# A change to a kernel

A Trainium2 kernel in raw Bass. Each change is traced through the code before it is run; then its result is given, and at the end why.

## The inputs

From the reference program:

~~~python
D_MODEL = 1024
BATCH = 1
SEQ = 512
DEPTH = 2
N_MIXERS = 2
N_MLA_LAYERS = (DEPTH + N_MIXERS - 1) // N_MIXERS
N_RNN_LAYERS = DEPTH // N_MIXERS
N_HEADS = 16
Q_LORA = 384
KV_LORA = 256
QK_NOPE = 64
QK_ROPE = 32
QK_HEAD = QK_NOPE + QK_ROPE
V_HEAD = 64
ROPE_THETA = 10000.0
Q_BLOCK = 128
D_RNN = D_MODEL
RNN_BLOCKS = 4
RNN_BW = D_RNN // RNN_BLOCKS
CONV_W = 4
LRU_C = 8.0
N_EXPERTS = 32
N_GROUPS = 8
EXPERTS_PER_GROUP = N_EXPERTS // N_GROUPS
TOP_K = 2
D_EXPERT = 512
MOE_BLOCK = 128
EPS = 1e-6
kernel_name = "hybrid_mla_rglru_grouped_moe_adaln"
~~~

The reference program's inputs, by name, type and shape:

~~~text
x: float32 [1, 512, 1024]
c: float32 [1, 1024]
positions: int32 [1, 512]
norm_mix: float32 [2, 1024]
norm_ffn: float32 [2, 1024]
w_ada: float32 [2, 1024, 6144]
b_ada: float32 [2, 6144]
mla_w_in: float32 [1, 1024, 672]
mla_q_a_norm: float32 [1, 384]
mla_kv_a_norm: float32 [1, 256]
mla_w_q_b: float32 [1, 384, 1536]
mla_w_kv_b: float32 [1, 256, 2048]
mla_q_norm: float32 [1, 96]
mla_k_norm: float32 [1, 96]
mla_w_o: float32 [1, 1024, 1024]
rnn_w_in: float32 [1, 1024, 2048]
rnn_conv_w: float32 [1, 4, 1024]
rnn_conv_b: float32 [1, 1024]
rnn_lam_f: float32 [1, 1024]
rnn_w_rf: float32 [1, 4, 256, 256]
rnn_b_rf: float32 [1, 1024]
rnn_w_if: float32 [1, 4, 256, 256]
rnn_b_if: float32 [1, 1024]
rnn_lam_b: float32 [1, 1024]
rnn_w_rb: float32 [1, 4, 256, 256]
rnn_b_rb: float32 [1, 1024]
rnn_w_ib: float32 [1, 4, 256, 256]
rnn_b_ib: float32 [1, 1024]
rnn_w_o: float32 [1, 1024, 1024]
w_router: float32 [1024, 32]
router_bias: float32 [32]
moe_w_gu: float32 [2, 32, 1024, 1024]
moe_w_dn: float32 [2, 32, 512, 1024]
~~~

## The kernel

This version passes the check below. Parts that the changes do not touch are left out, as marked.

~~~python
from contextlib import ExitStack
import numpy as np
import concourse.bass as bass
from concourse import mybir
P = 128
F32 = mybir.dt.float32
I32 = mybir.dt.int32
ALU = mybir.AluOpType
ACT = mybir.ActivationFunctionType
AX = mybir.AxisListType
D = 1024
SEQ = 512
KT = D // P
TT = SEQ // P
# ... lines 15 to 71 left out
VROW = {}
# ... lines 73 to 80 left out
STAGES = {}
# ... lines 82 to 84 left out
    STAGES[name] = len(OWNER)
# ... lines 86 to 119 left out
_stage("norm2", "AD" * 4)
_stage("xb0", "DD")
for _b in range(NBLK):
    _stage(f"gate_r{_b}", "AA")
    if _b < NBLK - 1:
        _stage(f"xb{_b + 1}", "DD")
# ... lines 126 to 129 left out
def before_in_bank(g):
    return max((n for n in range(g) if BANK[n] == BANK[g]), default=-1)
# ... lines 132 to 134 left out
def trunk(nc, x, c, positions, norm_mix, norm_ffn, w_ada, b_ada, mla_w_in, mla_q_a_norm, mla_kv_a_norm,
# ... lines 136 to 139 left out
    with ctx:
# ... lines 141 to 152 left out
        x_tok = sb("x_tok", [P, TT, D])
        gate_bc = sb("gate_bc", [P, 2, D])
        ident = sb("ident", [P, P])
        ones = sb("ones", [P, P])
        before = sb("before", [P, P])
# ... lines 158 to 172 left out
        ss = sb("ss", [P, TT])
        std = sb("std", [P, TT])
        rstd = sb("rstd", [P, TT])
        eps = sb("eps", [P, 1])
# ... lines 177 to 270 left out
        xn_rnn = view(arena, 10240, TT, D)
# ... lines 272 to 306 left out
        acc1 = acc1 + [acc1_last]
        xn_moe = view(arena, 12288, TT, D)
        xg = view(arena, 12288, 2, D)
        xgT = view(arena, 14336, 2, KT, P)
        yo = view(arena, 16384, 4, QD)
        hsil = view(arena, 17408, 2, QF)
        hmid = view(arena, 17664, 2, QF)
        hmidT = view(arena, 17920, 2, P)
        y_pair = [view(t, 0, 2, 2 * D) for t in ring_dn]
        lam_c = sb("lam_c", [P, 2, KT])
        first_s = sb("first_s", [P, 4])
        S = {}
        for name in (
                "x_in", "c_in", "rows_in", "misc_in", "brow_in", "pool_const", "mrow_set", "mrow_in", "c_ready", "ada_in0", "ada_in1",
                "ada_in2", "ada_in3", "cols_made", "ffn_in", "more_pe", "more_pool",
                "ada_used", "unit", "a_free", "d_free", "dve_order", "act_order", "pool_order", "pool_step", "cols_set",
                "mod_ready", "resid_ready", "ss_ready", "rstd_ready", "xn_ready", "w_in_in", "w_qb_in", "w_kvb_in",
# ... lines 324 to 330 stand in the diff
                "stage_in2", "stage_used", "acc1_zero", "acc1_bias", "y_in0", "y_in1", "y_in2", "y_in3", "ov_done", "out_done",
                "wx_in", "wg_in", "wr_in", "xc_ready", "gz_ready", "gs_ready", "gelu_ready", "t_ready", "rc_ready", "st_ready",
                "y_ready", "lam_abs", "lam_exp"):
            S[name] = ctx.enter_context(nc.semaphore(name))
        OV = [{n: ctx.enter_context(nc.semaphore(f"more{l}_{n}")) for n in (
            "w_in", "idx", "gathered", "xT_made", "xT_ready", "gu_done", "sil", "hmid", "hmidT",
            "dn_done", "yo", "scattered")} for l in range(2)]
        block = ctx.enter_context(nc.Block())
        def bank(g):
            return ps[:, BANK[g], :]
        def chunk(u, k):
            return slice(k, D, KT) if u else slice(k * P, (k + 1) * P)
        def counts(value):
            return not (isinstance(value, int) and value <= 0)
        def emptied(g):
            who, n = evacuated(g)
            return S["a_free" if who == "A" else "d_free"], n
        def last_of(name, count):
            return {OWNER[g]: g for g in range(STAGES[name], STAGES[name] + count)}.values()
# ... lines 350 to 353 left out
            def then(ins):
                n[0] += 1
                ins.then_inc(S[name], 1)
                eng.wait_ge(S[name], n[0])
# ... lines 358 to 360 left out
        NORM_XN = (xn_mla, xn_moe, xn_rnn, xn_moe)
# ... lines 362 to 385 left out
        def _(sp):
# ... lines 387 to 395 left out
            sp.dma_start(x_tok[:, :, :], x[0].rearrange("(i p) d -> p i d", p=P)).then_inc(S["x_in"], 16)
# ... lines 397 to 420 left out
            for l in range(2):
                if l == 0:
# ... lines 423 to 438 left out
                    sp.wait_ge(S["cond_saved"], 16 * TILES)
                    sp.dma_start(GU[2].rearrange("p k n -> p (k n)"), gu_rows(l, 2)).then_inc(S["gu_in2"], 16)
                    sp.dma_start(DN[2].rearrange("p k n -> p (k n)"), dn_rows(l, 2)).then_inc(S["dn_in2"], 16)
                else:
                    sp.dma_start(w_o, rnn_w_o[0].rearrange("(k p) n -> p k n", p=P)).then_inc(S["w_o_in"], 16)
                    for b in range(1, NBLK):
                        sp.wait_ge(S["unit"], STAGES[f"xb{b - 1}"] + 2)
# ... lines 446 to 466 left out
                sp.wait_ge(S["order_ready"], l + 1)
# ... lines 468 to 493 left out
            for i in range(TT):
                sp.wait_ge(S["resid_ready"], 3 * TT + i + 1)
                sp.dma_start(out_rows[i], x_tok[:, i, :]).then_inc(S["out_done"], 16)
            sp.wait_ge(S["out_done"], 16 * TT)
        @block.gpsimd
        def _(pool):
# ... lines 500 to 502 left out
            then(g.memset(ident[:, :], 0.0))
            then(g.memset(ones[:, :], 1.0))
            then(g.memset(pick[:, :, :], 0.0))
            then(g.affine_select(out=ident[:, :], in_=ident[:, :], compare_op=ALU.not_equal, fill=1.0, base=0,
# ... lines 507 to 529 left out
            g.memset(eps[:, :], EPS).then_inc(S["pool_const"], 1)
# ... lines 531 to 555 left out
            for l in range(2):
# ... lines 557 to 566 left out
                pool.wait_ge(S["xn_saved"], 16 * TT * (l + 1))
# ... lines 568 to 622 left out
        def _(pe):
            mm, tr = nc.tensor.matmul, nc.tensor.transpose
# ... lines 625 to 629 left out
            tr(bank(g)[:, 0:NVROW], vrows[:, :], ident[0:NVROW, 0:NVROW]).then_inc(S["unit"], 1)
            tr(bank(g + 1)[:, 0:48], brows[:, :], ident[0:48, 0:48]).then_inc(S["unit"], 1)
            tr(bank(g + 2)[:, 0:7], mrows[:, :], ident[0:7, 0:7]).then_inc(S["unit"], 1)
            def sum_columns(g, acc, dst0, u):
                for k in range(KT):
                    last = mm(bank(g)[:, dst0 + k:dst0 + k + 1], acc[:, chunk(u, k)], ones[:, 0:1],
# ... lines 636 to 643 left out
            def norm_transposes(u, ks=range(KT)):
                xn = NORM_XN[u]
                for k in ks:
                    g = STAGES[f"norm{u}"] + k
                    if before_in_bank(g) >= 0:
                        pe.wait_ge(*emptied(before_in_bank(g)))
                    for i in range(TT):
                        if k == 0:
                            pe.wait_ge(S["xn_ready"], 4 * u + i + 1)
                        last = tr(bank(g)[:, i * P:(i + 1) * P], xn[:, i, chunk(u, k)], ident[:, :])
                    last.then_inc(S["unit"], 1)
            def shift_logits(l):
                g = STAGES[f"shift{l}"]
                pe.wait_ge(*emptied(before_in_bank(g)))
                pe.wait_ge(S["route_ready"], l + 1)
                mm(bank(g)[:, 0:NE], ones[:, :], shift_sum, start=True, stop=True).then_inc(S["unit"], 1)
            def tile_transposed(l, i):
                pe.wait_ge(S["resid_ready"], 8 * l + i + 1)
                for part in range(2):
                    g = STAGES[f"tile{l}_{i}"] + part
                    pe.wait_ge(*emptied(before_in_bank(g)))
                    for k in range(4):
                        last = tr(bank(g)[:, k * P:(k + 1) * P], x_tok[:, i, chunk(1, 4 * part + k)], ident[:, :])
                    last.then_inc(S["unit"], 1)
            def tile_logits(l, i):
                g = STAGES[f"logits{l}_{i // (TT - 1)}"]
                if i in (0, TT - 1):
                    pe.wait_ge(*emptied(before_in_bank(g)))
                for part in range(2):
                    pe.wait_ge(*emptied(STAGES[f"tile{l}_{i}"] + part))
# ... lines 674 to 678 left out
            def route_beside(l, n):
# ... lines 680 to 685 left out
                if n == 2 * TT - 1:
                    tile_logits(l, TT - 2).then_inc(S["unit"], 1)
                    tile_transposed(l, TT - 1)
                    tile_logits(l, TT - 1).then_inc(S["unit"], 1)
                    g = STAGES[f"fold{l}"]
                    pe.wait_ge(*emptied(before_in_bank(g)))
                    for i in range(TT):
                        if i in (0, TT - 1):
                            pe.wait_ge(*emptied(STAGES[f"logits{l}_{i // (TT - 1)}"]))
# ... lines 695 to 697 left out
            def project_out(l, src):
                for i in range(TT):
                    for hf in range(2):
                        g = STAGES[f"proj{l}_{2 * i + hf}"]
                        pe.wait_ge(*emptied(before_in_bank(g)))
# ... lines 703 to 707 left out
            for last_unit in last_of("setup", 3):
                pe.wait_ge(*emptied(last_unit))
            pe.wait_ge(S["ada_used"], 2)
            sum_columns(2, gate_bc[:, 0, :], 0, 0)
            norm_transposes(0, range(KT - 1))
# ... lines 713 to 715 left out
            norm_transposes(0, range(KT - 1, KT))
            pe.wait_ge(S["w_in_in"], 16)
            def lat_tile(i):
                for hf, width in enumerate((HALF, LAT - HALF)):
                    g = STAGES[f"lat{i}"] + hf
                    pe.wait_ge(*emptied(before_in_bank(g)))
                    for k in range(KT):
                        if i == 0 and hf == 0:
                            pe.wait_ge(*emptied(STAGES["norm0"] + k))
# ... lines 725 to 727 left out
            def lat_transposes(i):
                for last_unit in last_of(f"lat{i}", 2):
                    pe.wait_ge(*emptied(last_unit))
                for part, chunks in enumerate((range(0, 3), range(3, 5))):
                    g = STAGES[f"latT{i}"] + part
                    pe.wait_ge(*emptied(before_in_bank(g)))
                    for n, ch in enumerate(chunks):
                        last = tr(bank(g)[:, n * P:(n + 1) * P], lat[:, i, ch * P:(ch + 1) * P], ident[:, :])
                    last.then_inc(S["unit"], 1)
            def q_tile(i):
                pe.wait_ge(*emptied(STAGES[f"latT{i}"]))
                for n in range(3):
                    g = STAGES[f"q{i}"] + n
                    pe.wait_ge(*emptied(before_in_bank(g)))
# ... lines 742 to 751 left out
            for n in range(2):
                g = STAGES["ffncols0"] + n
                pe.wait_ge(*emptied(before_in_bank(g)))
# ... lines 755 to 763 left out
            pe.wait_ge(*emptied(STAGES[f"latT{TT - 1}"] + 1))
            for n in range(4):
                for i in range(TT):
                    g = STAGES["kv"] + 4 * n + i
                    pe.wait_ge(*emptied(before_in_bank(g)))
# ... lines 769 to 772 left out
            for n in range(4):
                g = STAGES["gate0"] + n
                if before_in_bank(g) >= 0:
                    pe.wait_ge(*emptied(before_in_bank(g)))
                pe.wait_ge(S["ada_used"], 2 * (n // 2 + 5))
                sum_rows(g, gate_bc[:, n // 2, :], n // 2, n % 2).then_inc(S["unit"], 1)
            for last_unit in last_of("kv", 16):
                pe.wait_ge(*emptied(last_unit))
            for last_unit in last_of("gate0", 4):
                pe.wait_ge(*emptied(last_unit))
            def head_transposes(h):
# ... lines 784 to 788 left out
                for b, src in ((0, qn), (1, kn)):
                    for i in range(TT):
                        last = tr(ps[0:QK, b, i * P:(i + 1) * P], src[:, i, :], ident[:, :])
# ... lines 792 to 803 left out
            def pair_spread(it):
                pe.wait_ge(S["rrec_ready"], 2 * it)
                for qt in range(TT):
                    for hb in range(2):
                        last = mm(ps[hb * VH:(hb + 1) * VH, 0, qt * P:(qt + 1) * P],
                                  rrec[:, hb * TT + qt:hb * TT + qt + 1].to_broadcast([P, VH]), ident[:, :],
                                  start=True, stop=True)
                last.then_inc(S["spread_done"], 1)
            def head_step(it, p, last_pair=False, tail=False):
# ... lines 813 to 833 left out
                if not (isinstance(s, int) and (s < 3 or s >= NSTEP + 3)):
# ... lines 835 to 840 left out
                    for kt in range(TT):
                        last = tr(ps[:, 6, kt * P:(kt + 1) * P], probs[(p - 3) % 4][:, kt * P:(kt + 1) * P], ident[:, :])
# ... lines 843 to 850 left out
                head_step(H // 2 - 1, p, last_pair=True)
            for p in range(4):
                head_step(H // 2, p, tail=True)
            pe.wait_ge(S["o_done"], H // 2)
            pe.wait_ge(S["w_o_in"], 16)
            project_out(0, oT)
            def conditioning_rows():
                pe.wait_ge(S["stage_used"], 6 * KT)
                for n in range(3):
                    g = STAGES["cond1"] + n
                    pe.wait_ge(*emptied(before_in_bank(g)))
                    for s_ in range(TILES):
                        ch, hf = divmod(TILES * n + s_, 2)
                        last = mm(bank(g)[s_ * ROWS:(s_ + 1) * ROWS, :], ones[:, 0:ROWS],
                                  acc1[ch][:, hf * HALF:(hf + 1) * HALF], start=True, stop=True)
                    last.then_inc(S["unit"], 1)
# ... lines 867 to 875 stand in the diff
                            g = STAGES[f"{name}{b}"] + m
# ... lines 877 to 882 stand in the diff
                    channels("xb", 0, w_xb, "wx_in")
                    for b in range(NBLK):
                        channels("gate_r", b, w_gt, "wg_in")
                        if b < NBLK - 1:
                            channels("xb", b + 1, w_xb, "wx_in")
                        pe.wait_ge(S["wr_in"], 64 * (b + 1))
                        pe.wait_ge(S["xc_ready"], b + 1)
                        for n in range(8):
                            mat, m = divmod(n, 2)
                            g = STAGES[f"rg{b}"] + n
                            if before_in_bank(g) >= 0:
                                pe.wait_ge(*emptied(before_in_bank(g)))
                            for k in range(2):
                                last = mm(bank(g), w_rg[:, 2 * mat + k, m * P:(m + 1) * P], xc_[b % 2][:, k, :],
                                          start=(k == 0), stop=(k == 1))
                            last.then_inc(S["unit"], 1)
# ... lines 899 to 901 left out
                    for ks in (range(ready), range(ready, KT)):
                        if ks[0]:
                            pe.wait_ge(S["y_ready"], NBLK)
                        for n in range(2 * TT):
                            i, hf = divmod(n, 2)
                            g = STAGES[f"proj1_{n}"]
                            if ks[0] == 0:
                                pe.wait_ge(*emptied(before_in_bank(g)))
# ... lines 910 to 915 left out
                pe.wait_ge(S["chosen_ready"], l + 1)
                g = STAGES[f"rank{l}"]
                for n in range(2):
                    pe.wait_ge(*emptied(before_in_bank(g + n)))
# ... lines 920 to 923 left out
                pe.wait_ge(S["pre_ready"], l + 1)
                mm(bank(g)[:, 0:NE], ones[:, :], chosen_sums[:, 3, 0:NE], start=True, stop=True).then_inc(S["unit"], 1)
                mm(later, ones[:, :], chosen_sums[:, 0:TT - 1, 0:NE], start=False, stop=True).then_inc(S["unit"], 1)
                for n in range(2):
                    pe.wait_ge(*emptied(STAGES[f"logits{l}_{n}"]))
                pe.wait_ge(S["hot01_ready"], TT * (l + 1))
                for k in range(KT):
                    for i in range(TT):
                        last = mm(ps[:, k // 4, (k % 4) * P:(k % 4 + 1) * P], x_tok[:, i, chunk(1, k)], hot01[:, i, :],
                                  start=(i == 0), stop=(i == TT - 1))
                last.then_inc(S["xT_made"], 1)
                def slots_products():
                    g = STAGES[f"slots{l}"]
                    for n in range(2):
                        pe.wait_ge(*emptied(before_in_bank(g + n)))
                    for n in range(2 * TT):
                        pe.wait_ge(S["hot_ready"], 2 * TT * l + n + 1)
# ... lines 941 to 943 left out
                    pe.wait_ge(S["hot_wt_ready"], l + 1)
# ... lines 945 to 948 left out
                pe.wait_ge(*emptied(STAGES[f"fold{l}"]))
                pe.wait_ge(*emptied(STAGES[f"rank{l}"]))
                if l == 0:
                    for last_unit in last_of("cond1", 3):
                        pe.wait_ge(*emptied(last_unit))
                base = NB * l
                def rows_transposed(t):
# ... lines 956 to 959 left out
                    for k in range(KT):
                        last = tr(ps[:, k // 4, (k % 4) * P:(k % 4 + 1) * P], xg[:, t % 2, chunk(1, k)],
                                  ident[:, :])
# ... lines 963 to 987 left out
                def more_blocks():
# ... lines 989 to 991 left out
                    with pe.Fori(0, MAX_EXTRA // GROUP) as group:
                        with pe.If(n_more > group * GROUP):
                            with pe.Fori(group * GROUP, group * GROUP + GROUP) as u:
                                pe.wait_ge(o["gathered"], u * 16 + 16)
                                for k in range(KT):
                                    last = tr(ps[:, k // 4, (k % 4) * P:(k % 4 + 1) * P], xg[:, MORE_SET, chunk(1, k)], ident[:, :])
# ... lines 998 to 1037 left out
        def _(act):
# ... lines 1039 to 1066 left out
            def rms_stats(u):
                xn = NORM_XN[u]
                for i in range(TT):
                    if u == 0:
                        act.wait_ge(S["x_in"], 16)
                    else:
                        act.wait_ge(S["resid_ready"], 4 * (u - 1) + i + 1)
                    last = A(xn[:, i, :], x_tok[:, i, :], ACT.Square, accum_out=ss[:, i:i + 1])
                then(last)
                A(std[:, :], ss[:, :], ACT.Sqrt, bias=eps[:, :], scale=1.0 / D).then_inc(S["ss_ready"], 1)
            def modulated(u):
                act.wait_ge(S["mod_ready"], u + 1)
                for k, g in mine(f"norm{u}", KT, "A"):
                    act.wait_ge(S["unit"], g + 1)
                    A(hT[:, k, :], bank(g), ACT.Identity, scale=scale_col[:, u, k:k + 1],
                      bias=shift_col[:, u, k:k + 1]).then_inc(S["a_free"], 1)
            rms_stats(0)
            act.wait_ge(S["rstd_ready"], 1)
            for i in range(TT):
                A(xn_mla[:, i, :], x_tok[:, i, :], ACT.Copy, scale=rstd[:, i:i + 1]).then_inc(S["xn_ready"], 1)
            modulated(0)
            def latT_out(i):
                g = STAGES[f"latT{i}"]
                act.wait_ge(S["unit"], g + 1)
                for ch in range(3):
                    last = A(latT[:, ch, i * P:(i + 1) * P], bank(g)[:, ch * P:(ch + 1) * P], ACT.Copy,
                             scale=mcols[:, ch:ch + 1])
                last.then_inc(S["a_free"], 1)
            def head_squares(n, out, in_):
                if counts(n - 1):
                    act.wait_ge(S["sq_used"], n - 1)
                A(out, in_, ACT.Square).then_inc(S["sq_ready"], 1)
            def q_tile_out(i):
                act.wait_ge(S["lat_scaled"], i + 1)
                g = STAGES[f"q{i}"]
                for n in range(3):
                    act.wait_ge(S["unit"], g + n + 1)
                    A(q_flat[:, (3 * i + n) * HALF:(3 * i + n + 1) * HALF], bank(g + n), ACT.Copy,
                      scale=lat_r[:, 0, i:i + 1]).then_inc(S["a_free"], 1)
                act.wait_ge(S["a_free"], evacuated(g + 2)[1])
                head_squares(i, sq_tmp[:, i % 2, :], q_flat[:, i * H * QK:(i + 1) * H * QK])
            for i in range(TT):
                g = STAGES[f"lat{i}"]
                act.wait_ge(S["unit"], g + 1)
                A(lat[:, i, 0:HALF], bank(g), ACT.Copy).then_inc(S["a_free"], 1)
                act.wait_ge(*emptied(g))
                act.wait_ge(*emptied(g + 1))
                then(A(lat_sq_tmp, lat[:, i, 0:QL], ACT.Square, accum_out=lat_ss[:, 0, i:i + 1]))
                then(A(lat_sq_tmp[:, 0:KVL], lat[:, i, QL:QL + KVL], ACT.Square, accum_out=lat_ss[:, 1, i:i + 1]))
                A(lat_r[:, 0, i:i + 1], lat_ss[:, 0, i:i + 1], ACT.Sqrt, bias=eps[:, :], scale=1.0 / QL)
                A(lat_r[:, 1, i:i + 1], lat_ss[:, 1, i:i + 1], ACT.Sqrt, bias=eps[:, :], scale=1.0 / KVL
# ... lines 1118 to 1120 left out
                if i == 1:
# ... lines 1122 to 1124 left out
                    A(lam_t[:, 1, :], lam_t[:, 0, :], ACT.Exp, scale=-1.0).then_inc(S["lam_exp"], 1)
# ... lines 1126 to 1129 left out
            def rk_std(n):
                act.wait_ge(S["qk_var"], n + 2)
                A(rk[:, :, 4 * n:4 * n + 4], rk[:, :, 4 * n:4 * n + 4], ACT.Sqrt, bias=eps[:, :], scale=1.0 / QK
                  ).then_inc(S["qk_std"], 1)
            for n in range(4):
                for i in range(TT):
                    g = STAGES["kv"] + 4 * n + i
                    act.wait_ge(S["unit"], g + 1)
                    A(kv_tok[:, i, 4 * n:4 * n + 4, :].rearrange("p h d -> p (h d)"), bank(g), ACT.Copy,
                      scale=lat_r[:, 1, i:i + 1]).then_inc(S["a_free"], 1)
# ... lines 1140 to 1142 left out
                if n == 0:
                    act.wait_ge(S["qk_var"], 1)
                    A(rq, rq, ACT.Sqrt, bias=eps[:, :], scale=1.0 / QK).then_inc(S["qk_std"], 1)
# ... lines 1146 to 1148 left out
            def q_out(h, hb):
                act.wait_ge(S["qkT_made"], h + 1)
                A(qT[0:QK, hb, :], ps[0:QK, 0, :], ACT.Copy, scale=q_gain[0:QK, :]).then_inc(S["qT_ready"], 1)
            def head_step(it, p, last_pair=False, tail=False):
                s = it * 8 + p
                if p % 2 == 1 and not (isinstance(s, int) and (s < 3 or s >= NSTEP + 3)):
# ... lines 1155 to 1158 left out
                    A(probsT[:, hb, :, qt * P:(qt + 1) * P], ps[:, 6, :].rearrange("p (a b) -> p a b", a=TT), ACT.Copy
                      ).then_inc(S["pT_a"], 1)
                if not tail:
# ... lines 1162 to 1168 left out
                    A(probs[p % 4], ps[:, 2 + p % 4, :], ACT.Exp, bias=nmax[:, p % 4:p % 4 + 1],
                      accum_out=rsum[:, p:p + 1]).then_inc(S["p_ready"], 1)
                if p == (3 if tail else 4) and counts(it):
                    act.wait_ge(S["spread_done"], it)
                    A(oT[:, at(it - 1), :].rearrange("p o q -> p (o q)"), ps[:, 0, :], ACT.Copy).then_inc(S["spread_out"], 1)
                if p % 4 == 2 and not tail and not (last_pair and p == 6):
                    q_out(it * 2 + p // 4 + 1, (p // 4 + 1) % 2)
            act.wait_ge(S["cols_set"], 1)
            q_out(0, 0)
            for p in range(8):
                head_step(0, p)
            with act.Fori(1, H // 2 - 1) as it:
                for p in range(8):
                    head_step(it, p)
            for p in range(8):
                head_step(H // 2 - 1, p, last_pair=True)
            for p in range(4):
# ... lines 1186 to 1192 stand in the diff
                            act.wait_ge(S["y_ready"], b - 1)
                        for m, g in mine(f"gate_r{b}", 2, "A"):
                            act.wait_ge(S["unit"], g + 1)
                            A(gate_[b % 2][:, m, :], bank(g), ACT.Copy).then_inc(S["a_free"], 1)
                        act.wait_ge(S["gz_ready"], b + 1)
                        A(gtmp, gtmp, ACT.Sigmoid, scale=GELU_SCALE).then_inc(S["gs_ready"], 1)
                        if counts(b):
                            act.wait_ge(S["y_ready"], b)
                        for n in range(8):
                            mat, m = divmod(n, 2)
                            g = STAGES[f"rg{b}"] + n
                            act.wait_ge(S["unit"], g + 1)
                            col = VROW[("b_rf", "b_if", "b_rb", "b_ib")[mat]] + 2 * b + m
                            dst = (r_s, i_s)[mat % 2][:, (mat // 2) * 2 + m, :]
                            last = A(dst, bank(g), ACT.Sigmoid, bias=vcols[:, col:col + 1])
                            last.then_inc(S["a_free"], 1)
                        act.wait_ge(S["a_free"], evacuated(STAGES[f"rg{b}"] + 7)[1])
                        for dr in range(2):
                            for m in range(2):
                                last = A(t_s[:, dr * 2 + m, :], r_s[:, dr * 2 + m, :], ACT.Tanh,
                                         scale=lam_c[:, dr, 2 * b + m:2 * b + m + 1])
                        last.then_inc(S["t_ready"], 1)
                        act.wait_ge(S["t_ready"], b + 1)
                        act.wait_ge(S["rc_ready"], b + 1)
                        A(t_s, t_s, ACT.Sqrt).then_inc(S["st_ready"], 1)
                def root(i):
                    act.wait_ge(S["resid_ready"], 8 * l + i + 1)
                    then(A(xn_moe[:, i, :], x_tok[:, i, :], ACT.Square, accum_out=ss[:, i:i + 1]))
                    A(std[:, i:i + 1], ss[:, i:i + 1], ACT.Sqrt, bias=eps[:, :], scale=1.0 / D).then_inc(S["std_ready"], 1)
                def tile_out(i):
                    for part, g in mine(f"tile{l}_{i}", 2, "A"):
                        act.wait_ge(S["unit"], g + 1)
                        A(xT[:, i % 2, part * HALF:(part + 1) * HALF], bank(g), ACT.Copy).then_inc(S["a_free"], 1)
                def rows_saved(i):
                    act.wait_ge(S["rstd_ready"], TT * l + i + 2)
                    A(xn_moe[:, i, :], x_tok[:, i, :], ACT.Copy, scale=rstd[:, i:i + 1]).then_inc(S["xn_ready"], 1)
                    act.wait_ge(S["xn_ready"], 4 * (2 * l + 1) + i + 1)
                    act.dma_start(xn_dram[i * P:(i + 1) * P, :], xn_moe[:, i, :]).then_inc(S["xn_saved"], 16)
                g = STAGES[f"shift{l}"]
                act.wait_ge(S["unit"], g + 1)
                A(shift_bc, bank(g)[:, 0:NE], ACT.Copy).then_inc(S["a_free"], 1)
                for i in range(TT):
                    if i == TT - 1:
                        g = STAGES[f"logits{l}_0"]
                        act.wait_ge(S["unit"], g + 1)
                        A(lgT[:, 0:(TT - 1) * P], bank(g)[:, 0:(TT - 1) * P], ACT.Copy).then_inc(S["a_free"], 1)
                    root(i)
                    tile_out(i)
                    rows_saved(i)
                act.wait_ge(S["d_free"], evacuated(STAGES[f"fold{l}"])[1])
                A(scores.rearrange("p i e -> p (i e)"), scores.rearrange("p i e -> p (i e)"), ACT.Sigmoid
                  ).then_inc(S["scores_ready"], 1)
                if l == 0:
                    for n, g in mine("cond1", 3, "A"):
                        act.wait_ge(S["unit"], g + 1)
                        A(cond_rows[:, n, :], bank(g), ACT.Copy).then_inc(S["a_free"], 1)
                    act.wait_ge(S["a_free"], evacuated(STAGES["cond1"] + 2)[1])
                    by_tile = cond_dram.rearrange("(n s) c -> s n c", s=TILES)
                    for s_ in range(TILES):
                        act.dma_start(by_tile[s_:s_ + 1], cond_rows[s_ * ROWS:s_ * ROWS + 1, :, :]
                                      ).then_inc(S["cond_saved"], 16)
                base = NB * l
                u = 2 * l + 1
                def rows_out(t):
# ... lines 1257 to 1259 left out
                    for k in range(4):
                        last = A(xgT[:, t % 2, k, :], ps[:, 0, k * P:(k + 1) * P], ACT.Identity,
                                 scale=scale_col[:, u, k:k + 1], bias=shift_col[:, u, k:k + 1])
                    last.then_inc(S["xT_a"], 1)
                rows_out(0)
                def conditioning_in():
                    act.wait_ge(S["cond_saved"], 16 * TILES)
                    chunk_of = lambda ch: cond_dram[2 * ch:2 * ch + 2, :].rearrange("h c -> (h c)")
                    act.dma_start(shift_col[:, 3, :], chunk_of(3).rearrange("(p k) -> p k", k=KT)).then_inc(S["cond_in"], 16)
                    act.dma_start(scale_col[:, 3, :], chunk_of(4).rearrange("(p k) -> p k", k=KT)).then_inc(S["cond_in"], 16)
                    act.dma_start(gate_bc[:, 0, :], chunk_of(2).partition_broadcast(P)).then_inc(S["cond_in"], 16)
                    for s_ in range(TILES):
                        part = slice(s_ * ROWS, (s_ + 1) * ROWS)
                        act.dma_start(gate_bc[part, 1, QD:2 * QD],
                                      chunk_of(5)[s_ * QD:(s_ + 1) * QD].partition_broadcast(ROWS)
                                      ).then_inc(S["cond_in"], 16)
                    act.dma_start(shift_col[:, 2, :], chunk_of(0).rearrange("(p k) -> p k", k=KT)).then_inc(S["cond_in"], 16)
                    act.dma_start(scale_col[:, 2, :], chunk_of(1).rearrange("(p k) -> p k", k=KT)).then_inc(S["cond_in"], 16)
                def more_blocks():
# ... lines 1279 to 1282 left out
                    with act.Fori(0, MAX_EXTRA // GROUP) as group:
                        with act.If(n_more > group * GROUP):
                            with act.Fori(group * GROUP, group * GROUP + GROUP) as ub:
                                act.wait_ge(o["xT_made"], ub + 1)
                                for k in range(KT):
                                    last = A(xgT[:, MORE_SET, k, :], ps[:, k // 4, (k % 4) * P:(k % 4 + 1) * P], ACT.Identity,
                                             scale=scale_col[:, u, k:k + 1], bias=shift_col[:, u, k:k + 1])
# ... lines 1290 to 1306 left out
        def _(dve):
# ... lines 1308 to 1325 left out
            def shift_out(u, g, col0, bias):
                dve.wait_ge(S["unit"], g + 1)
                src = bank(g)[:, col0:col0 + KT]
                if bias is None:
                    return v.tensor_copy(shift_col[:, u, :], src)
                return v.tensor_tensor(shift_col[:, u, :], src, bias, ALU.add)
            def scale_out(u, g, col0, bias):
# ... lines 1333 to 1335 left out
                if bias is not None:
                    then(v.tensor_tensor(scale_col[:, u, :], src, bias, ALU.add))
# ... lines 1338 to 1349 left out
            ada_half(0)
            ada_half(1)
            for n, (dst, width) in enumerate(((vcols, NVROW), (bcols, 48), (mcols, 7))):
                g = STAGES["setup"] + n
                dve.wait_ge(S["unit"], g + 1)
                v.tensor_copy(dst[:, :], bank(g)[:, 0:width]).then_inc(S["d_free"], 1)
            dve.wait_ge(S["d_free"], 3)
            dve.wait_ge(S["ss_ready"], 1)
            v.reciprocal(rstd[:, :], std[:, :]).then_inc(S["rstd_ready"], 1)
            ada_half(2)
            ada_half(3)
            dve.wait_ge(S["cols_made"], 1)
            v.tensor_tensor(shift_col[:, 0, :], ps[:, 2, 0:KT], bcols[:, CHUNKS[0] * KT:(CHUNKS[0] + 1) * KT], ALU.add)
            then(v.tensor_tensor(scale_col[:, 0, :], ps[:, 2, KT:2 * KT], bcols[:, CHUNKS[1] * KT:(CHUNKS[1] + 1) * KT],
                                 ALU.add))
            v.scalar_tensor_tensor(out=scale_col[:, 0, :], in0=scale_col[:, 0, :], scalar=1.0,
# ... lines 1366 to 1378 stand in the diff
                    v.tensor_scalar(hT[:, k, :], bank(g), scale_col[:, u, k:k + 1], shift_col[:, u, k:k + 1],
                                    ALU.mult, ALU.add).then_inc(S["d_free"], 1)
            modulated(0)
            for dr, name in enumerate(("lam_f", "lam_b")):
                lam = vcols[:, VROW[name]:VROW[name] + KT]
                part = slice(dr * KT, (dr + 1) * KT)
                then(v.tensor_scalar(lam_t[:, 2, part], lam, -1.0, 0.0, ALU.mult, ALU.max))
                then(v.tensor_scalar(lam_t[:, 3, part], lam, 0.0, None, ALU.max))
                then(v.tensor_tensor(lam_t[:, 0, part], lam_t[:, 2, part], lam_t[:, 3, part], ALU.add))
            v.tensor_copy(q_gain[0:QK, :], mcols[0:QK, 5:6]).then_inc(S["lam_abs"], 1)
            dve.wait_ge(S["lam_abs"], 1)
            v.tensor_scalar(q_gain[0:QK, :], q_gain[0:QK, :], float(QK) ** -0.5, None, ALU.mult
                            ).then_inc(S["cols_set"], 1)
            def lat_tile_out(i):
                g = STAGES[f"lat{i}"] + 1
                dve.wait_ge(S["unit"], g + 1)
                v.tensor_copy(k_pe_raw[:, i, :], bank(g)[:, LAT - ROPE - HALF:LAT - HALF])
                v.tensor_copy(lat[:, i, HALF:LAT], bank(g)[:, 0:LAT - HALF]).then_inc(S["d_free"], 1)
            def lat_scale(i):
                dve.wait_ge(S["lat_stat"], i + 1)
                v.reciprocal(lat_r[:, :, i], lat_r[:, :, i]).then_inc(S["lat_scaled"], 1)
# ... lines 1400 to 1479 left out
            v.reciprocal(rq, rq).then_inc(S["rope_done"], 1)
            for n in range(4):
# ... lines 1482 to 1489 left out
                v.reciprocal(group, group).then_inc(S["rope_done"], 1)
# ... lines 1491 to 1510 left out
            def head_step(it, p, last_pair=False, tail=False):
# ... lines 1512 to 1516 left out
                if p % 4 == 2 and not (isinstance(s, int) and s < 6):
# ... lines 1518 to 1521 left out
                    v.reciprocal(rrec[:, r * TT:(r + 1) * TT], rsum[:, r * TT:(r + 1) * TT]
# ... lines 1523 to 1554 left out
            then(v.reciprocal(z, z))
# ... lines 1556 to 1558 left out
            for odd in (13, 11, 9, 7, 5, 3, 1):
                then(v.tensor_tensor(ser, ser, z2, ALU.mult))
                then(v.tensor_scalar(ser, ser, 1.0 / odd, None, ALU.add))
            then(v.tensor_tensor(ser, ser, z, ALU.mult))
            then(v.scalar_tensor_tensor(out=ser, in0=ser, scalar=2.0, in1=lam_t[:, 2, :], op0=ALU.mult, op1=ALU.add))
            then(v.tensor_scalar(ser, ser, LRU_C / 2, None, ALU.mult))
            def route_weights(l):
                u = 2 * l + 1
                dve.wait_ge(S["mod_ready"], u + 1)
                dve.wait_ge(S["router_in"], 16)
                if l == 0:
                    v.tensor_reduce(folder, ident.rearrange("p (s e) -> p e s", s=TILES), AX.X, ALU.add)
                per_k = lambda t: t.rearrange("p (k o) -> p k o", o=1).to_broadcast([P, KT, NE])
                v.tensor_tensor(w_route, router_w[:, :, :], per_k(scale_col[:, u, :]), ALU.mult)
                then(v.tensor_tensor(w_shift, router_w[:, :, :], per_k(shift_col[:, u, :]), ALU.mult))
                v.tensor_reduce(shift_sum, w_shift.rearrange("p k e -> p e k"), AX.X, ALU.add
                                ).then_inc(S["route_ready"], 1)
# ... lines 1576 to 1581 stand in the diff
                v.tensor_copy(xT[:, i % 2, HALF:2 * HALF], bank(g)).then_inc(S["d_free"], 1)
            def logits_out(l):
                g = STAGES[f"logits{l}_1"]
                dve.wait_ge(S["unit"], g + 1)
                v.tensor_copy(lgT[:, (TT - 1) * P:SEQ], bank(g)[:, (TT - 1) * P:SEQ]).then_inc(S["d_free"], 1)
                g = STAGES[f"fold{l}"]
                dve.wait_ge(S["unit"], g + 1)
                dve.wait_ge(S["rstd_ready"], TT * (l + 1) + 1)
                dve.wait_ge(S["a_free"], evacuated(STAGES[f"shift{l}"])[1])
                for i in range(TT):
                    last = v.scalar_tensor_tensor(out=scores[:, i, :], in0=bank(g)[:, i * NE:(i + 1) * NE],
                                                  scalar=rstd[:, i:i + 1], in1=shift_bc, op0=ALU.mult, op1=ALU.add)
                last.then_inc(S["d_free"], 1)
            def residual(l):
                if l == 0:
                    dve.wait_ge(S["acc1_bias"], 48)
                for i in range(TT):
                    for hf in range(2):
                        if l == 0:
                            for j in range(3):
                                ada_row(KT + 2 * i + hf, j, 3 + j)
                        if hf and i:
                            inverse_root(l, i - 1)
                        if 2 * i + hf == 2 * TT - 1:
                            tile_out(l, TT - 2)
                        g = STAGES[f"proj{l}_{2 * i + hf}"]
                        part = slice(hf * HALF, (hf + 1) * HALF)
                        dve.wait_ge(S["unit"], g + 1)
                        v.tensor_tensor(prod[:, hf, :], bank(g), gate_bc[:, 0, part], ALU.mult
                                        ).then_inc(S["d_free"], 1)
                        dve.wait_ge(S["d_free"], evacuated(g)[1])
                        ins = v.tensor_tensor(x_tok[:, i, part], x_tok[:, i, part], prod[:, hf, :], ALU.add)
# ... lines 1614 to 1620 stand in the diff
                    then(v.memset(xb_pad[:, :, pad - 1:pad], 0.0))
                    def convolution(b):
                        xc = xc_[b % 2]
                        if counts(b - 1):
                            dve.wait_ge(S["unit"], STAGES[f"rg{b - 2}"] + 8)
                        if counts(b):
                            dve.wait_ge(S["xc_ready"], b)
                        for m, g in mine(f"xb{b}", 2, "D"):
                            dve.wait_ge(S["unit"], g + 1)
                            v.tensor_copy(xb_pad[:, m, 2:2 + SEQ], bank(g)).then_inc(S["d_free"], 1)
                        dve.wait_ge(S["d_free"], evacuated(STAGES[f"xb{b}"] + 1)[1])
                        for tap in range(4):
                            for m in range(2):
                                ch = 2 * b + m
                                w = vcols[:, VROW["conv_w"] + tap * KT + ch:VROW["conv_w"] + tap * KT + ch + 1]
                                src = xb_pad[:, m, tap:tap + SEQ]
                                if tap == 0:
                                    bias = vcols[:, VROW["conv_b"] + ch:VROW["conv_b"] + ch + 1]
                                    ins = v.tensor_scalar(xc[:, m, :], src, w, bias, ALU.mult, ALU.add)
# ... lines 1640 to 1646 left out
                    for b in range(NBLK):
# ... lines 1648 to 1653 left out
                        then(v.reciprocal(rc_s, rc_s))
# ... lines 1655 to 1708 left out
                dve.wait_ge(S["scores_ready"], l + 1)
# ... lines 1710 to 1732 left out
                dve.wait_ge(S["xn_saved"], 16 * TT * (l + 1))
# ... lines 1734 to 1739 left out
                v.tensor_tensor(chosen[:, :, :], one1, one2, ALU.add).then_inc(S["chosen_ready"], 1)
                dve.wait_ge(S["chosen_ready"], l + 1)
                then(v.tensor_tensor(chosen_sums[:, 1, 0:NE], chosen[:, 0, :], chosen[:, 1, :], ALU.add))
                then(v.tensor_tensor(chosen_sums[:, 2, 0:NE], chosen_sums[:, 1, 0:NE], chosen[:, 2, :], ALU.add))
                v.tensor_tensor(chosen_sums[:, 3, 0:NE], chosen_sums[:, 2, 0:NE], chosen[:, 3, :], ALU.add
                                ).then_inc(S["pre_ready"], 1)
# ... lines 1746 to 1750 left out
                for i in range(TT):
                    for e in range(2):
                        ins = v.tensor_scalar(hot01[:, i, e * 2 * ROWS:(e + 1) * 2 * ROWS], col_id[:, 1:2 * ROWS + 1],
                                              key01[:, i, e:e + 1], rstd[:, i:i + 1], ALU.is_equal, ALU.mult)
                    ins.then_inc(S["hot01_ready"], 1)
# ... lines 1756 to 1762 left out
                then(v.reciprocal(den[:, 0:TT], den[:, 0:TT]))
# ... lines 1764 to 1779 left out
                v.tensor_copy(order_i[0:NE, :], ord_f[0:NE, NE:NE + 1]).then_inc(S["order_ready"], 1)
# ... lines 1781 to 1821 left out
                for n in range(2 * TT):
                    v.tensor_scalar(hot_row[:, n, :], row_id[:, :], row8[:, n:n + 1], val[:, n:n + 1],
                                    ALU.is_equal, ALU.mult)
                    v.tensor_scalar(hot_col[:, n, :], col_id[:, :], col8[:, n:n + 1], None, ALU.is_equal
                                    ).then_inc(S["hot_ready"], 1)
# ... lines 1827 to 1839 left out
                ins.then_inc(S["hot_wt_ready"], 1)
# ... lines 1841 to 1851 left out
                def conditioning_set():
                    dve.wait_ge(S["cond_in"], 16 * (5 + TILES))
# ... lines 1854 to 1879 left out
                        down_out(n - 1)
                        more_blocks()
                    if n == TILES:
                        down_out(n - 1)
                        rows_out(1)
                    if l == 0 and n == 3 * TILES:
                        conditioning_set()
                    if n % TILES == TILES - 1 and n >= TILES and n // TILES + 1 < NU:
                        rows_out(n // TILES + 1)
                    if n >= 2:
                        hmid_out(n)
                    if n not in (0, TILES, MORE_BLOCK + 1):
                        down_out(n - 1)
                down_out(NB - 1)
                for i in range(TT):
                    dve.wait_ge(S[f"y_in{i}"], 16 * (l + 1))
# ... lines 1896 to 1901 stand in the diff
        'rnn_b_ib', 'rnn_w_o', 'w_router', 'router_bias', 'moe_w_gu', 'moe_w_dn']
_OUTS = [((1, 512, 1024), 'float32')]
def kernel(**inputs):
    import numpy as _np
    import concourse.bacc as _bacc
    from concourse import mybir as _mybir
    from concourse.bass_utils import run_bass_kernel_spmd as _run
    nc = _bacc.Bacc("TRN2", target_bir_lowering=False, num_devices=1)
    arrays, args = {}, []
    for name in _INS:
        a = _np.ascontiguousarray(inputs[name])
        arrays[f"in_{name}_dram"] = a
        args.append(nc.dram_tensor(f"in_{name}_dram", a.shape, _mybir.dt.from_np(a.dtype), kind="ExternalInput").ap())
    for i, (shape, dtype) in enumerate(_OUTS):
        dt = _mybir.dt.from_np(_np.dtype(dtype))
        args.append(nc.dram_tensor(f"out_{i}_dram", shape, dt, kind="ExternalOutput").ap())
# ... lines 1918 to 1921 left out
~~~

## The check

Each version is built for the chip and then run in the instruction-level simulator with its race detector on. The run must end, and the outputs must be finite and agree with the reference within bounds. A version can fail by a data race, a semaphore race, a deadlock, NaN or inf, wrong values, a read of memory that it has not written, or a refusal by the build. The simulator fills memory that was never written with NaN and refuses most reads of bytes that still belong to an earlier tile.

## Change 1, to the kernel above

~~~diff
--- before.py
+++ after.py
@@ -324,7 +324,7 @@
                 "w_o_in", "angle_ready", "trig_ready", "ropeq_done", "lat_stat", "lat_scaled", "sq_ready", "sq_used", "qk_var",
                 "qk_std", "rope_done", "qkn_ready", "qkT_made", "qT_ready", "kT_ready", "s_ready", "nmax_ready",
                 "p_ready", "spread_done", "spread_out", "pT_made", "pT_a", "pT_d", "pv_done", "rrec_ready", "o_done", "router_in",
-                "scores_ready", "route_ready", "pre_ready", "hot01_ready", "std_ready", "cond_saved", "cond_in", "chosen_ready", "order_ready", "hot_ready", "hot_wt_ready", "xn_saved",
+                "scores_ready", "route_ready", "pre_ready", "hot01_ready", "std_ready", "mix_std", "mix_rstd", "cond_saved", "cond_in", "chosen_ready", "order_ready", "hot_ready", "hot_wt_ready", "xn_saved",
                 "slots_ready", "more_ready", "xg_clear", "gathered0", "gathered1", "scattered0",
                 "scattered1", "scattered2", "scattered3", "gu_in0", "gu_in1", "gu_in2", "dn_in0", "dn_in1", "dn_in2", "gu_done", "dn_done", "xT_made",
                 "xT_a", "xT_d", "sil_ready", "hmid_ready", "hmidT_ready", "yo_ready", "stage_in0", "stage_in1",
@@ -867,9 +867,15 @@
             conditioning_rows()
             for l in range(2):
                 if l == 1:
-                    norm_transposes(2)
-                    for last_unit in last_of("norm2", 8):
-                        pe.wait_ge(*emptied(last_unit))
+                    for i in range(TT):
+                        pe.wait_ge(S["xn_ready"], 4 * 2 + i + 1)
+                        for k in range(KT):
+                            g = STAGES["norm2"] + k
+                            if i == 0:
+                                pe.wait_ge(*emptied(before_in_bank(g)))
+                            last = tr(bank(g)[:, i * P:(i + 1) * P], xn_rnn[:, i, chunk(1, k)], ident[:, :])
+                            if i == TT - 1:
+                                last.then_inc(S["unit"], 1)
                     def channels(name, b, w, w_sem):
                         pe.wait_ge(S[w_sem], 16 * (b + 1))
                         for m in range(2):
@@ -877,6 +883,8 @@
                             if before_in_bank(g) >= 0:
                                 pe.wait_ge(*emptied(before_in_bank(g)))
                             for k in range(KT):
+                                if name == "xb" and b == 0 and m == 0:
+                                    pe.wait_ge(*emptied(STAGES["norm2"] + k))
                                 last = mm(bank(g), w[:, k, m * P:(m + 1) * P], hT[:, k, :],
                                           start=(k == 0), stop=(k == KT - 1))
                             last.then_inc(S["unit"], 1)
@@ -1186,7 +1194,19 @@
                 head_step(H // 2, p, tail=True)
             for l in range(2):
                 if l == 1:
-                    rms_stats(2)
+                    def mix_root(i):
+                        act.wait_ge(S["resid_ready"], TT + i + 1)
+                        then(A(xn_rnn[:, i, :], x_tok[:, i, :], ACT.Square, accum_out=ss[:, i:i + 1]))
+                        A(std[:, i:i + 1], ss[:, i:i + 1], ACT.Sqrt, bias=eps[:, :], scale=1.0 / D).then_inc(S["mix_std"], 1)
+                    def mix_rows(i):
+                        act.wait_ge(S["mix_rstd"], i + 1)
+                        A(xn_rnn[:, i, :], x_tok[:, i, :], ACT.Copy, scale=rstd[:, i:i + 1]).then_inc(S["xn_ready"], 1)
+                    mix_root(0)
+                    mix_root(1)
+                    mix_rows(0)
+                    mix_root(2)
+                    mix_rows(1)
+                    mix_root(3)
                     modulated(2)
                     for b in range(NBLK):
                         if counts(b - 1):
@@ -1366,13 +1386,6 @@
                                    in1=vcols[:, VROW["norm_mix"]:VROW["norm_mix"] + KT], op0=ALU.add, op1=ALU.mult
                                    ).then_inc(S["mod_ready"], 1)
             dve.wait_ge(S["mod_ready"], 1)
-            def normalise(u):
-                xn = NORM_XN[u]
-                dve.wait_ge(S["ss_ready"], u // 2 + 1)
-                then(v.reciprocal(rstd[:, :], std[:, :]))
-                for i in range(TT):
-                    v.tensor_scalar(xn[:, i, :], x_tok[:, i, :], rstd[:, i:i + 1], None, ALU.mult
-                                    ).then_inc(S["xn_ready"], 1)
             def modulated(u):
                 for k, g in mine(f"norm{u}", KT, "D"):
                     dve.wait_ge(S["unit"], g + 1)
@@ -1576,6 +1589,9 @@
             def inverse_root(l, i):
                 dve.wait_ge(S["std_ready"], TT * l + i + 1)
                 v.reciprocal(rstd[:, i:i + 1], std[:, i:i + 1]).then_inc(S["rstd_ready"], 1)
+            def mix_inverse(i):
+                dve.wait_ge(S["mix_std"], i + 1)
+                v.reciprocal(rstd[:, i:i + 1], std[:, i:i + 1]).then_inc(S["mix_rstd"], 1)
             def tile_out(l, i):
                 (_, g), = mine(f"tile{l}_{i}", 2, "D")
                 dve.wait_ge(S["unit"], g + 1)
@@ -1614,7 +1630,11 @@
                     ins.then_inc(S["resid_ready"], 1)
             for l in range(2):
                 if l == 1:
-                    normalise(2)
+                    for i in (2, 3):
+                        mix_inverse(i)
+                        dve.wait_ge(S["mix_rstd"], i + 1)
+                        v.tensor_scalar(xn_rnn[:, i, :], x_tok[:, i, :], rstd[:, i:i + 1], None, ALU.mult
+                                        ).then_inc(S["xn_ready"], 1)
                     modulated(2)
                     dve.wait_ge(S["unit"], STAGES["norm2"] + 8)
                     then(v.memset(xb_pad[:, :, 0:2], 0.0))
@@ -1896,6 +1916,8 @@
                     y = y_pair[i // 2][:, i % 2, :]
                     then(v.tensor_tensor(x_tok[:, i, :], x_tok[:, i, :], y[:, 0:D], ALU.add))
                     v.tensor_tensor(x_tok[:, i, :], x_tok[:, i, :], y[:, D:2 * D], ALU.add).then_inc(S["resid_ready"], 1)
+                    if l == 0 and 0 < i < TT - 1:
+                        mix_inverse(i - 1)
 _INS = ['x', 'c', 'positions', 'norm_mix', 'norm_ffn', 'w_ada', 'b_ada', 'mla_w_in', 'mla_q_a_norm', 'mla_kv_a_norm',
         'mla_w_q_b', 'mla_w_kv_b', 'mla_q_norm', 'mla_k_norm', 'mla_w_o', 'rnn_w_in', 'rnn_conv_w', 'rnn_conv_b',
         'rnn_lam_f', 'rnn_w_rf', 'rnn_b_rf', 'rnn_w_if', 'rnn_b_if', 'rnn_lam_b', 'rnn_w_rb', 'rnn_b_rb', 'rnn_w_ib',
~~~

### Trace

1. Hunks in order.
 - Names: two semaphores, `mix_std` and `mix_rstd`.
 - PE, `l == 1`: transposes of `xn_rnn` become tile-outer, chunk-inner over the eight `norm2` units, waiting on `xn_ready` 9 to 12. The block of waits on all emptied `norm2` units goes.
 - PE `channels`: for `xb` 0, m 0, a wait per k on `emptied(norm2 + k)`.
 - ACT: `rms_stats(2)` becomes `mix_root`/`mix_rows` on `xn_rnn`, `ss`, `std`, `rstd`. Rows 0 and 1 are scaled on ACT.
 - DVE: `normalise` goes and `mix_inverse` arrives. Rows 2 and 3 are scaled on DVE.
 - DVE, end of the `l == 0` loop: `mix_inverse(i - 1)` for i = 1, 2.

2. Semaphore names. Both enter the list that builds `S`. Two more are small growth, and the total cannot be formed with lines left out. `ss_ready` loses its second increment, and its only printed wait for 2, inside `normalise`, goes too. The remaining printed wait is for 1, met by `rms_stats(0)`.

3. Can the chain across ACT and DVE lock? `resid_ready` is 4 after mixer 0.
 - DVE i=0 makes it 5, so `mix_root(0)` runs and `mix_std`=1.
 - DVE i=1 makes it 6 before `mix_inverse(0)`, which waits `mix_std` 1 and makes `mix_rstd` 1.
 - ACT `mix_root(1)` needs 6 and makes `mix_std` 2; `mix_rows(0)` needs `mix_rstd` 1.
 - DVE i=2 makes 7, then `mix_inverse(1)` needs `mix_std` 2 and makes `mix_rstd` 2.
 - ACT `mix_root(2)` needs 7; `mix_rows(1)` needs `mix_rstd` 2; `mix_root(3)` needs 8, which DVE i=3 gives with no mix wait in that trip.
 - DVE then takes `mix_std` 3 and 4.
 Every wait has an earlier source, so there is no cycle.

4. Data of the statistics. `then(A(...Square...accum_out=ss...))` waits for completion before Sqrt reads `ss`. Sqrt increments `mix_std`, and DVE waits on it before the reciprocal. For rows 0 and 1, ACT waits on `mix_rstd`; for rows 2 and 3, `dve.wait_ge(S["mix_rstd"], i + 1)` covers the same-engine read of a fresh per-partition scalar, a hazard the Vector page warns of. The scratch Square into `xn_rnn[:, 2, :]` finishes before `mix_std` 3, so the DVE overwrite is ordered. All operands are SBUF and legal.

5. Memory of `xn_rnn`: arena 10240 to 14336, overlapping `xg` at 12288. The removed `rms_stats(2)` waited on `4 * (u - 1) + i + 1` = 5 to 8 before writing the same rows; `mix_root` waits on `TT + i + 1`, again 5 to 8. The first write to each row has the same guard. For `rstd`, the earlier ACT readers in `rows_saved` precede `xn_saved`, on which DVE waits for 16 * TT before routing.

6. Who increments `xn_ready`? ACT adds four in u=0, and `rows_saved` at l=0 adds four more: 8. In the new phase ACT adds rows 0 and 1, and DVE adds rows 2 and 3. PE waits for 9, 10, 11, 12 and takes these as rows 0, 1, 2, 3. Must the increments come in row order?

7. Wait 9. The first DVE increment, row 2, needs `mix_std` 3, from Sqrt of `mix_root(2)`. On ACT that follows `mix_rows(0)` in the FIFO queue, and the Trainium skill's PSUM page calls ScalarE strict FIFO. Between them `then` waits on the Square issued after `mix_rows(0)`. So row 0 comes first, and 9 means row 0.

8. Wait 10. ACT order is `mix_root(2)`, then `mix_rows(1)`. Once Sqrt of `mix_root(2)` has raised `mix_std` to 3, DVE may run `mix_inverse(2)` and the row 2 `tensor_scalar`. Does DVE wait on anything that follows `mix_rows(1)`? Its waits are `mix_std` >= 3 and its own `mix_rstd` >= 3. The first is met before `mix_rows(1)`; the second is DVE's own increment. DVE's trip i=3 before that waits on `y_in3` and `dve_order`-style completion through `then`, neither of which follows `mix_rows(1)`. Conversely, ACT's `mix_rows(1)` waits only on `mix_rstd` 2. Hence the row 1 increment by ACT and the row 2 increment by DVE are unordered. `xn_ready` can reach 10 by row 0 plus row 2.

9. Consequence. PE, released at 10, issues `tr(bank(g)[:, P:2P], xn_rnn[:, 1, chunk(1, k)], ...)`. On the schedule where row 2 lands first, row 1 may still hold the Square scratch or be under ACT's write. No other PE wait before that read names row 1, since k-loops for i > 0 have only the `xn_ready` wait. Likely timing favours row 1: DVE still has two 1024-wide adds for tile 3 while ACT does one Square, one Sqrt and one Copy. That makes wrong numbers unlikely, but timing is not an ordering.

10. Wait 11 and 12. DVE row 3 needs `mix_std` 4, after `mix_root(3)`, whose Square is queued after `mix_rows(1)` and completed through `then`. Row 3 therefore follows rows 0, 1 and 2, so 11 means the first three and 12 all. The ambiguity is confined to 10.

11. PE banks. Each `norm2` unit now stays open across all four tiles. That needs eight distinct banks; the stage bank assignment is left out, so it cannot be settled from the lines. Transposes go to disjoint columns and do not accumulate. The first wait, `xn_ready` 9, follows `mix_rstd` 1, hence DVE's `down_out(NB - 1)`, so the previous FFN reads are done.

12. `channels`: is hT guarded after the block of waits went? For `xb` 0, m 0 each k waits on `emptied(norm2 + k)` before reading `hT[:, k, :]`. m 1 and later calls come after all eight on the in-order PE queue. That closes.

13. Weighing. Handshakes, buffers and hT guards hold. The fault is `xn_ready` shared by two engines whose increments for rows 1 and 2 are unordered, with PE's wait for 10 satisfiable by either. This exists on the semaphore itself whatever the timing; the unguarded read of row 1 follows from it as a data race, and wrong values only on a rarer schedule. A semaphore race is expected to be reported first.

Verdict before the run: it fails with a semaphore race (chance of passing: 12 in 100).

### Result

The version failed with a semaphore race.

~~~text
SemaphoreRace: DVE (I-14511) increments semaphore 130:xn_ready from 10 to 11 and is not ordered after PE (I-7764)'s wait for it >= 10, which can be met by Activation (I-12483) (incremented it to 10) and also by this update: on hardware the wait may pass after either.
~~~

## Trying a fix

Step 8 found this. PE I-7764 is the wait for `xn_ready` >= 10; Activation I-12483 is row 1's increment in `mix_rows(1)`; DVE I-14511 is row 2's `tensor_scalar`, counted 10 to 11. The repair is to order DVE's increment after row 1's, keeping the split.

~~~diff
--- before.py
+++ after.py
@@ -1634,4 +1634,5 @@
                         mix_inverse(i)
                         dve.wait_ge(S["mix_rstd"], i + 1)
+                        dve.wait_ge(S["xn_ready"], 4 * 2 + i)
                         v.tensor_scalar(xn_rnn[:, i, :], x_tok[:, i, :], rstd[:, i:i + 1], None, ALU.mult
                                         ).then_inc(S["xn_ready"], 1)
~~~

DVE now waits for 10 before row 2 and 11 before row 3, so each increment follows those that PE's waits counted. The total stays 12, so later waits from 13 still match. No lock arises: `mix_rows(1)` needs only `mix_rstd` 2 and `resid_ready` 7, both raised earlier by DVE. The remaining risk is a hidden fault in the eight simultaneously open `norm2` banks, whose assignment is not printed; it seems small. Chance of passing: 87 in 100.

The patched version passed the check.

The run confirms that ordering DVE's increments after `mix_rows(1)` removes the reported race; the patched version was not run on a chip. The patch cures the fault and keeps the split of rows. It gives up the overlap of DVE's row 2 scaling with ACT's row 1 copy. The wait for 11 adds no needed order: `mix_std` 4 already puts row 3 after row 1, and row 2 precedes it on DVE.

## Why change 1 failed

The rule follows from counted waits: an increment that a wait did not count and that could reach the waited value first must be ordered after the wait, or after the increments that it counted. PE reads the count as a row number, so this also decides which row it may read.

In the starting kernel DVE alone raised all four counts of this phase, in row order.

A chip could be harmed: with row 2 first, PE may transpose row 1 while it holds Square scratch or is being written. The code allows that order; not run.

The trace in hindsight. Steps 7 and 8 decided it: row 0 must come first, while rows 1 and 2 have no order.

Recounted, these hold: 4 + 4 = 8 before the mixer, PE waits 9 to 12, `resid_ready` 5 to 8, and row 3 held behind `mix_std` 4.

Step 9's guess that row 1 usually lands first fits the run, where Activation raised the count to 10. Step 8's "`dve_order`-style completion" guesses at a left-out part of DVE's `then`. Step 11 left the bank assignment open; the patched version keeps the same tile-outer loop over eight units, so the simulator run found no fault there. Step 3's finding that the chain has no cycle is borne out likewise; the patch's added waits brought none either.

To carry over. When a change splits the increments of one counting semaphore between two engines, check for each waited value whether an increment that the wait does not count could reach it first; order that increment after the wait or after the increments that the wait counts, or give each engine its own semaphore and recount later absolute waits on the old one.
